# A change to a kernel

A Trainium2 kernel in raw Bass. Each change is traced through the code before it is run; then its result is given, and at the end why.

## The inputs

From the reference program:

~~~python
D_MODEL = 1024
BATCH = 1
SEQ = 512
DEPTH = 1
CHUNK = 64
A_HEADS = 8
A_HEAD_DIM = 64
A_WIDTH = A_HEADS * A_HEAD_DIM
A_LEFT_CHUNKS = 8
A_BAND = (A_LEFT_CHUNKS + 1) * CHUNK
REL_CLIP = 128
B_BLOCK = 128
B_GROUPS = 4
B_WIDTH = D_MODEL // 2
B_GROUP_DIM = B_WIDTH // B_GROUPS
C_WIDTH = D_MODEL // 2
C_BLOCKS = 8
C_BLOCK_DIM = C_WIDTH // C_BLOCKS
CONV_WIDTH = 4
LRU_C = 8.0
N_BRANCH = 3
IN_COLS = 3 * A_WIDTH + 2 * B_WIDTH + 2 * C_WIDTH + N_BRANCH * D_MODEL
N_GROUPS = 4
EXPERTS_PER_GROUP = 4
N_EXPERTS = N_GROUPS * EXPERTS_PER_GROUP
TOP_K = 2
D_EXPERT = D_MODEL // 2
EPS = 1e-6
kernel_name = 'hybrid_streaming_gated_trunk'
~~~

The reference program's inputs, by name, type and shape:

~~~text
x: float32 [1, 512, 1024]
norm1_g: float32 [1, 1024]
w_in: float32 [1, 1024, 6656]
b_gate: float32 [1, 3, 1024]
rel_bias: float32 [1, 8, 257]
sgu_norm_g: float32 [1, 512]
sgu_w: float32 [1, 4, 128, 128]
sgu_b: float32 [1, 4, 128]
conv_w: float32 [1, 4, 512]
conv_b: float32 [1, 512]
rg_wa: float32 [1, 8, 64, 64]
rg_ba: float32 [1, 512]
rg_wx: float32 [1, 8, 64, 64]
rg_bx: float32 [1, 512]
rg_lambda: float32 [1, 512]
w_branch: float32 [1, 3, 512, 1024]
w_out: float32 [1, 1024, 1024]
norm2_g: float32 [1, 1024]
router_grp_w: float32 [1, 1024, 4]
router_grp_b: float32 [1, 4]
router_exp_w: float32 [1, 1024, 16]
router_exp_b: float32 [1, 16]
exp_w_gate: float32 [1, 16, 1024, 512]
exp_w_up: float32 [1, 16, 1024, 512]
exp_w_down: float32 [1, 16, 512, 1024]
final_norm_g: float32 [1024]
~~~

## The kernel

This version passes the check below. Parts that the changes do not touch are left out, as marked.

~~~python
from collections import namedtuple
from contextlib import ExitStack
import concourse.bass as bass
from concourse import mybir
F32 = mybir.dt.float32
F32R = mybir.dt.float32r
BF16 = mybir.dt.bfloat16
I32 = mybir.dt.int32
ALU = mybir.AluOpType
ACT = mybir.ActivationFunctionType
AX = mybir.AxisListType
P = 128
TOK = 512
NT = TOK // P
D = 1024
KD = D // P
AW = 512
HEADS = 8
DH = AW // HEADS
CHUNK = 64
NPAIR = AW // P
CLIP = 128
LRU_C = 8.0
CONV = 4
NG = 4
EPG = 4
NE = NG * EPG
DE = D // 2
EPS = 1e-6
NEG = -1e30
Q0, K0, V0, U0, SV0, XG0, XR0, GL0 = (AW * i for i in range(8))
HI_SLOTS = 4
RAW_MIX = 4
AHEAD = 3
PER_PAIR = 5
PER_OUT = 9
B_SV = 0
B_V = 4
B_PAIR = 8
B_GATE = B_PAIR + PER_PAIR * NPAIR
B_OUT = B_GATE + PER_OUT * NPAIR
B_EXP = B_OUT + 8
PER_TILE = 12
PAIRED = 14
XR, KK, QQ, UU, XG = range(PER_PAIR)
BRANCH_ORDER = (2, 1, 0)
PAR_LAM, PAR_CB, PAR_BA, PAR_BX, PAR_CW, PAR_GATE = (NPAIR * n for n in (0, 1, 2, 3, 4, 8))
N_PAR = PAR_GATE + 3 * KD
OVER = 7
MAX_TILES = NE + OVER
SLOT_TILES = MAX_TILES + 1
def on_pool(r):
    return r < 4 or r % 3 == 1
LO_DVE_0 = 32
def pool_before(r):
    return sum(on_pool(x) for x in range(r))
def build(nc, a, out):
    slots = nc.dram_tensor("slots", [SLOT_TILES * P, D], F32, kind="Internal").ap()
    toep = nc.dram_tensor("toep", [HEADS, P, 3 * P], F32, kind="Internal").ap()
# ... lines 60 to 62 left out
    w_g, w_u, w_d = a["exp_w_gate"][0], a["exp_w_up"][0], a["exp_w_down"][0]
    ctx = ExitStack()
    with ctx:
        def sem(name):
            return ctx.enter_context(nc.semaphore(name))
        def psum(name, shape, dt=F32):
            return ctx.enter_context(nc.psum_tensor(name, shape, dt))
        def sb(stack, name, shape, dt=F32):
            return stack.enter_context(nc.sbuf_tensor(name, shape, dt))
        raw = sb(ctx, "raw", [P, 6, 1024])
        w_hi = sb(ctx, "w_hi", [P, HI_SLOTS, 1024], F32R)
        w_lo = sb(ctx, "w_lo", [P, HI_SLOTS, 1024], F32R)
        ident = sb(ctx, "ident", [P, P])
        tile_table = sb(ctx, "tile_table", [P, 32], I32)
        stat = sb(ctx, "stat", [P, 8, NT])
        minus_half = sb(ctx, "minus_half", [P, 1])
        w_first = sb(ctx, "w_first", [P, 2, NT])
        slot_idx = sb(ctx, "slot_idx", [P, 2 * NT], I32)
        par = sb(ctx, "par", [P, N_PAR])
        chan = sb(ctx, "chan", [P, 8, NPAIR])
        att = sb(ctx, "att", [P, 2, 4])
        macc = sb(ctx, "macc", [P, 2, TOK])
        AREA_A, AREA_B = 30 * 256, 34 * 256
        with ExitStack() as s0:
            sb(s0, "pad_a0", [P, AREA_A + AREA_B])
            x0 = sb(s0, "x0", [P, NT, D])
            x0_sq = sb(s0, "x0_sq", [P, D])
            g1_rows = sb(s0, "g1_rows", [P, D])
        with ExitStack() as s1:
            v_rows = sb(s1, "v_rows", [P, NT, AW])
            bias = sb(s1, "bias", [P, HEADS, 2 * P])
            qT = sb(s1, "qT", [P, 2, TOK])
            kT = sb(s1, "kT", [P, 2, TOK])
            probs = sb(s1, "probs", [P, 2, TOK])
            probsT = sb(s1, "probsT", [P, TOK])
            sv_rows = sb(s1, "sv_rows", [P, NT, AW])
            sgu_wT = sb(s1, "sgu_wT", [P, 4, P])
# ... lines 100 to 102 left out
            wx_diag = sb(s1, "wx_diag", [P, NPAIR, P])
            xrT = sb(s1, "xrT", [P, CONV - 1 + TOK])
            conv = sb(s1, "conv", [P, TOK])
            rgate = sb(s1, "rgate", [P, TOK])
            igate = sb(s1, "igate", [P, TOK])
            decay = sb(s1, "decay", [P, TOK])
            gx = sb(s1, "gx", [P, TOK])
            gu = sb(s1, "gu", [P, TOK])
            sb(s1, "pad_b1", [P, AREA_B - (NT * AW + 4 * P + 4 * P + AW + 2 * NPAIR * P + CONV - 1 + 7 * TOK)])
# ... lines 112 to 138 left out
            raw_c = sb(s2, "raw_c", [P, 4, 1024])
        with ExitStack() as s3:
            sb(s3, "pad_a3", [P, AREA_A])
            raw_mg = sb(s3, "raw_mg", [P, 8, 1024])
        gate_buf = raw[:, 4:6, :].rearrange("p a (b n) -> p (a b) n", n=TOK)
        def turned_x(t):
            return ps[:, 2 * t:2 * t + 2, :].rearrange("p a (b n) -> p (a b) n", n=P)
        def macc_of(k):
            return gate_buf[:, 3, :] if k % 2 == 0 else macc[:, 0, :]
        def y_lo(t):
            return raw_mg[:, t, :]
        def y_hi(t):
            return raw_mg[:, 4 + t, :] if t < 3 else raw[:, 0, :]
        ps = psum("ps", [P, 8, 512])
        S = {n: sem(n) for n in (
            "x0_sq_done x0_stat x0_rstd x0_norm x0_turned xn_hi_done xn_done "
            "hi_act lo_pool lo_dve w_used taken "
            "ident_done consts_pool consts_dve zero_done zeros_stored "
            "g1_in chan_in diag_in sgu_in relb_in toep_rev toep_out bias_in bias_done route_in g2_in "
            "sgu_raw sguT_ps sguT_done mask_done sv_sq sv_stat sv_rstd sv_done sp_exp sp_done conv_done gates_ps gates_done "
            "decay_done mult_in mult_done u_done c_mid b_mid ch bh c_ready b_ready mix_ps "
            "scores_ps biased exped normed probsT_ps probsT_done out_ps a_hi a_ready "
            "gate_ready wb_taken macc_done mg_hi_done mg_done x_again x2_ps x2_done x2_sq x2_stat x2_rstd xn2_done "
            "xn2T_ps xn2T_done logits_ps gexp_in gexp_done eexp_done picked counts_ps routed scattered tab "
# ... lines 163 to 172 left out
        EVEN, ODD = (even_buf, even_in), (odd_buf, odd_in)
        def raw_buf(b):
            return raw[:, b % RAW_MIX, :] if b < B_EXP else even_buf[b - B_EXP]
        def landed(eng, b):
            if b < B_EXP:
                eng.wait_ge(raw_in[b % RAW_MIX], 16 * (b // RAW_MIX + 1))
            else:
                eng.wait_ge(even_in[b - B_EXP], 16)
        x_even, x_odd, y_even, y_odd = (xn2[:, n, :] for n in range(4))
        At = namedtuple("At", "i here here_count then then_count x x_in x_count y y_free y_count")
        def at_even(q):
            return At(2 * q, EVEN, 16 * q + 16, ODD, 16 * q + 16, x_odd, S["x_odd_in"], 16 * q + 16,
                      y_odd, S["y_odd_stored"], 16 * q)
        def at_odd(q):
            return At(2 * q + 1, ODD, 16 * q + 16, EVEN, 16 * q + 32, x_even, S["x_even_in"], 16 * q + 32,
                      y_even, S["y_even_stored"], 16 * q + 16)
        def at_last(n):
            count = 16 * (PAIRED // 2)
            return At(n + (PAIRED - 1), EVEN, n * 16 + count, EVEN, n * 16 + (count + 16),
                      x_even, S["x_even_in"], n * 16 + (count + 16), y_tile[:, :], S["y_last_stored"], n * 16)
        def loop_block(i, r):
            return i * PER_TILE + (B_EXP + 8 + r - PER_TILE)
        def place(at, r):
            (bufs, sems), count = (at.here, at.here_count) if r < PER_TILE else (at.then, at.then_count)
            return bufs[r % PER_TILE], sems[r % PER_TILE], count
        POOL_TILE = pool_before(8 + PER_TILE) - pool_before(8)
        DVE_TILE = PER_TILE - POOL_TILE
        def lo_wait(eng, b):
            if b < B_EXP:
                eng.wait_ge(S["lo_pool"], b + 1)
            elif on_pool(b - B_EXP):
                eng.wait_ge(S["lo_pool"], B_EXP + pool_before(b - B_EXP + 1))
            else:
                eng.wait_ge(S["lo_dve"], LO_DVE_0 + b - B_EXP + 1 - pool_before(b - B_EXP + 1))
        def lo_wait_loop(eng, i, r):
            tile = r // PER_TILE
            c = 8 + r % PER_TILE
            if on_pool(c):
                eng.wait_ge(S["lo_pool"], i * POOL_TILE + (B_EXP + pool_before(c + 1) + (tile - 1) * POOL_TILE))
            else:
                eng.wait_ge(S["lo_dve"],
                            i * DVE_TILE + (LO_DVE_0 + c + 1 - pool_before(c + 1) + (tile - 1) * DVE_TILE))
        def split_hi(b):
            landed(nc.scalar, b)
            if b >= HI_SLOTS:
                nc.scalar.wait_ge(S["w_used"], b - HI_SLOTS + 1)
            nc.scalar.activation(w_hi[:, b % HI_SLOTS, :], raw_buf(b), ACT.Copy)\
                .then_inc(S["hi_act"], 1)
        def split_hi_loop(at, r):
            buf, landed_in, count = place(at, r)
            nc.scalar.wait_ge(landed_in, count)
            nc.scalar.wait_ge(S["w_used"], loop_block(at.i, r) - (HI_SLOTS - 1))
            nc.scalar.activation(w_hi[:, (8 + r) % HI_SLOTS, :], buf, ACT.Copy).then_inc(S["hi_act"], 1)
        def split_lo(eng, b):
            eng.wait_ge(S["hi_act"], b + 1)
            eng.tensor_tensor(w_lo[:, b % HI_SLOTS, :], raw_buf(b),
                              w_hi[:, b % HI_SLOTS, :].bitcast(F32), ALU.subtract)\
               .then_inc(S["lo_pool"] if b < B_EXP or on_pool(b - B_EXP) else S["lo_dve"], 1)
        def split_lo_loop(eng, at, r):
            eng.wait_ge(S["hi_act"], loop_block(at.i, r) + 1)
            eng.tensor_tensor(w_lo[:, (8 + r) % HI_SLOTS, :], place(at, r)[0],
                              w_hi[:, (8 + r) % HI_SLOTS, :].bitcast(F32), ALU.subtract)\
               .then_inc(S["lo_pool"] if on_pool(8 + r) else S["lo_dve"], 1)
        def pair_block(j, r):
            return B_PAIR + PER_PAIR * j + r
        def out_block(m, r):
            return B_GATE + PER_OUT * m + r
        block = ctx.enter_context(nc.Block())
        @block.sync
        def _(sp):
            def rows2(w, k0, c0):
                return w[k0 * P:(k0 + 2) * P, c0:c0 + 512].rearrange("(k p) n -> p k n", p=P)
            def load(b, src, n_k):
                if b >= RAW_MIX:
                    lo_wait(sp, b - RAW_MIX)
                sp.dma_start(raw_buf(b).rearrange("p (k n) -> p k n", k=n_k), src).then_inc(raw_in[b % RAW_MIX], 16)
            def load_block(places, r, src):
                bufs, sems = places
                sp.dma_start(bufs[r].rearrange("p (k n) -> p k n", k=2), src).then_inc(sems[r], 16)
            def tile_source(e, before, r):
                if r < 4:
                    return rows2(w_g[e], 2 * r, 0)
                if r < 8:
                    return rows2(w_u[e], 2 * (r - 4), 0)
                return rows2(w_d[before], 2 * (r % 2), 512 * ((r - 8) // 2))
# ... lines 258 to 263 left out
            def cols(c0):
                return w_in[:, c0:c0 + P].rearrange("(k p) n -> p k n", p=P)
# ... lines 266 to 299 left out
            sp.wait_ge(S["logits_ps"], NT)
            def load_rows(k, dst, landed_in, turned):
                if turned is not None:
                    sp.wait_ge(S["xT_ps"], turned)
                sp.dma_start(dst, slots[bass.ds(k * P, P), :]).then_inc(landed_in, 16)
            def rows_after(i, places):
                if places is EVEN:
                    load_rows(i + 1, x_odd, S["x_odd_in"], i)
                else:
                    load_rows(i + 1, x_even, S["x_even_in"], i)
            def load_tile(i, places, tiles_back, e, before):
                for r in range(PER_TILE):
                    if r == 8:
                        if tiles_back == 1 or isinstance(i, int) and i >= PAIRED:
                            load_rows(i + 1, x_even, S["x_even_in"], i + 1)
                        else:
                            rows_after(i, places)
                    lo_wait_loop(sp, i, r - tiles_back * PER_TILE)
                    load_block(places, r, tile_source(e, before, r))
# ... lines 319 to 348 left out
        def _(pool):
# ... lines 350 to 361 left out
            pool.wait_ge(S["toep_rev"], 2)
            pool.dma_start(toep, probs[0:HEADS, 0, 0:3 * P].unsqueeze(1).to_broadcast([HEADS, P, 3 * P])).then_inc(S["toep_out"], 16)
            pool.wait_ge(S["toep_out"], 16)
            pool.dma_start(bias[:, :, :], bass.AP(toep.tensor, P - 1, [[3 * P - 1, P], [3 * P * P, HEADS], [1, 2 * P]]))\
                .then_inc(S["bias_in"], 16)
            pool.memset(gate_buf[:, 0:2, :], 0.0).then_inc(S["zero_done"], 1)
            for b in range(AHEAD, B_PAIR + AHEAD):
                split_lo(pool, b)
                if b == AHEAD + 1:
                    pool.wait_ge(S["bias_in"], 16)
                    pool.memset(bias[0:CHUNK, :, 3 * CHUNK:4 * CHUNK], NEG).then_inc(S["bias_done"], 1)
                    pool.wait_ge(S["sguT_done"], 1)
                    pool.affine_select(out=sgu_wT[:, :, :], in_=sgu_wT[:, :, :], compare_op=ALU.is_ge, fill=0.0,
# ... lines 375 to 406 left out
            for t in range(NT):
                for k in range(2):
                    pool.indirect_dma_start(
                        slots, bass.IndirectOffsetOnAxis(ap=slot_idx[:, 2 * t + k:2 * t + k + 1], axis=0),
                        xn2[:, t, :], None).then_inc(S["scattered"], 16)
            for r in range(AHEAD, 8 + AHEAD):
                if r < 8:
# ... lines 414 to 418 left out
            def tile(at):
                for r in range(PER_TILE):
                    if on_pool(8 + r + AHEAD):
                        split_lo_loop(pool, at, r + AHEAD)
# ... lines 423 to 431 left out
            if on_pool(8 + AHEAD):
                split_lo_loop(pool, at_last(n_last), AHEAD)
            def gather(k, dst, t):
                pool.indirect_dma_start(
                    dst, None, slots,
                    bass.IndirectOffsetOnAxis(ap=slot_idx[:, 2 * t + k:2 * t + k + 1], axis=0))\
                    .then_inc(got_in[k][t], 16)
# ... lines 439 to 449 left out
        def _(act):
            act.dma_start(g1_rows[:, :], a["norm1_g"][0:1, :].broadcast_to([P, D])).then_inc(S["g1_in"], 16)
            act.dma_start(probs[0:HEADS, 1, 0:2 * CLIP + 1], a["rel_bias"][0]).then_inc(S["relb_in"], 16)
            act.dma_start(sgu_g_sb[:, :], a["sgu_norm_g"][0:1, :].broadcast_to([P, AW])).then_inc(S["sgu_in"], 16)
            act.dma_start(sgu_b_sb[:, :, :].rearrange("p g t -> p (g t)"),
# ... lines 455 to 479 left out
            act.wait_ge(S["sp_exp"], 1)
            act.activation(chan[:, 1, :], chan[:, 0, :], ACT.Exp, scale=-1.0).then_inc(S["sp_exp"], 1)
            for b in range(B_SV, B_V):
                split_hi(b + AHEAD)
# ... lines 484 to 489 left out
            for t in range(NT):
                act.wait_ge(S["taken"], t + 1)
                if t > 0:
                    act.wait_ge(S["sv_sq"], t)
                else:
                    act.wait_ge(S["sguT_done"], 1)
                act.activation(gx[:, :], sv_rows[:, t, :], ACT.Square, accum_out=stat[:, 2, t:t + 1])\
                   .then_inc(S["sv_sq"], 1)
            act.wait_ge(S["w_used"], B_PAIR)
            for t in range(NT):
                act.activation(v_rows[:, t, :], ps[:, 4 + t, :], ACT.Copy).then_inc(S["taken"], 1)
            def exps(n):
                w = P * (n % NT + 1)
                act.wait_ge(S["biased"], n + 1)
                act.activation(probs[:, n % 2, 0:w], probs[:, n % 2, 0:w], ACT.Exp, bias=att[:, n % 2, 0:1],
                               accum_out=att[:, n % 2, 1:2]).then_inc(S["exped"], 1)
            def take_probsT(n):
                w = P * (n % NT + 1)
                act.wait_ge(S["probsT_ps"], n + 1)
                if n >= 1:
                    act.wait_ge(S["out_ps"], n)
                act.activation(probsT[:, 0:w], ps[:, 6, 0:w], ACT.Copy).then_inc(S["probsT_done"], 1)
            def attention(jp, u):
                if 3 <= u < 11:
                    take_probsT(8 * jp + u - 3)
                if u < 8:
                    exps(8 * jp + u)
            def a_out_hi(jp):
                act.wait_ge(S["out_ps"], 8 * (jp + 1))
                act.activation(br_hi[:, 0, jp, :], ps[:, 7, :], ACT.Copy).then_inc(S["a_hi"], 1)
            def take(b, dst, func):
                act.wait_ge(S["w_used"], b + 1)
                act.activation(dst, ps[:, b % 2, :], func).then_inc(S["taken"], 1)
            def c_hi(j):
                act.wait_ge(S["c_mid"], j + 1)
                act.activation(br_hi[:, 2, j, :], gx[:, :], ACT.Copy).then_inc(S["ch"], 1)
            def b_hi(j):
                act.wait_ge(S["b_mid"], j + 1)
                act.activation(br_hi[:, 1, j, :], gu[:, :], ACT.Copy).then_inc(S["bh"], 1)
            for j in range(NPAIR):
                for r in range(PER_PAIR):
                    b = pair_block(j, r)
                    split_hi(b + AHEAD)
                    if r == XR and j > 0:
                        if j > 1:
                            act.wait_ge(S["c_ready"], j - 1)
# ... lines 536 to 577 left out
            def gate(m, o, c):
                g = 6 * m + 2 * o + c
                br = BRANCH_ORDER[o]
                act.wait_ge(S["w_used"], out_block(m, 3 * o + c) + 1)
                if g >= 3:
                    act.wait_ge(S["wb_taken"], g - 2)
                else:
                    act.wait_ge(S["zeros_stored"], 16 * SLOT_TILES)
                act.activation(gate_buf[:, g % 3, :], ps[:, c, :], ACT.Sigmoid,
                               bias=par[:, PAR_GATE + KD * br + 2 * m + c:PAR_GATE + KD * br + 2 * m + c + 1]).then_inc(S["gate_ready"], 1)
            def mg_hi_part(k):
                act.wait_ge(S["macc_done"], k + 1)
                act.activation(mg_hi[:, k, :], macc_of(k), ACT.Copy).then_inc(S["mg_hi_done"], 1)
            for m in range(NPAIR):
                n = 0
                for r in range(PER_OUT):
                    b = out_block(m, r)
                    split_hi(b + AHEAD)
                    if m == 0 and r == 0:
                        act.wait_ge(S["c_ready"], NPAIR - 1)
                        take(b - 1, gx[:, :], ACT.Gelu_apprx_tanh)
                    if r > 0 and (r - 1) % 3 < 2:
                        gate(m, (r - 1) // 3, (r - 1) % 3)
                    if m == 0:
                        for _ in range(2 if r % 3 == 2 else 3):
                            if n < 11:
                                attention(NPAIR - 1, n)
                            n += 1
                        if r == 1:
                            c_hi(NPAIR - 1)
                            b_hi(NPAIR - 1)
                        if r == 5:
                            a_out_hi(NPAIR - 1)
                    if r == 0 and m > 0:
                        for c in range(2):
                            mg_hi_part(2 * (m - 1) + c)
# ... lines 614 to 646 left out
            act.wait_ge(S["gexp_in"], 1)
            act.activation(route[:, 4, 0:4 * NG], route[:, 3, 0:4 * NG], ACT.Exp).then_inc(S["gexp_done"], 1)
            act.wait_ge(S["gexp_in"], 2)
            act.activation(route[:, 12, :], route[:, 11, :], ACT.Exp).then_inc(S["eexp_done"], 1)
            def xT_hi_part(n):
                act.wait_ge(S["xT_ps"], n)
                act.activation(xT_hi[:, :, :].rearrange("p k n -> p (k n)"),
                               ps[:, 3:5, :].rearrange("p a n -> p (a n)"), ACT.Copy)\
                   .then_inc(S["xT_hi_done"], 1)
            def silu_part(used):
                act.wait_ge(S["w_used"], used)
                act.activation(silu[:, :], ps[:, 0, :], ACT.Silu).then_inc(S["silu_done"], 1)
            def hT_hi_part(n):
                act.wait_ge(S["hT_ps"], n)
                act.activation(hT_hi[:, :, :].rearrange("p k n -> p (k n)"), ps[:, 2, :], ACT.Copy)\
                   .then_inc(S["hT_hi_done"], 1)
            def y_part(used, at):
                n = at.i
                act.wait_ge(S["w_used"], used)
                act.wait_ge(at.y_free, at.y_count)
                act.activation(at.y[:, 0:512], ps[:, 5, :], ACT.Copy).then_inc(S["y_act"], 1)
                act.wait_ge(S["y_act"], n + 1)
                act.wait_ge(S["y_dve"], n + 1)
                act.dma_start(slots[bass.ds((n - 1) * P, P), :], at.y).then_inc(at.y_free, 16)
# ... lines 671 to 684 left out
            def tile(at):
                i = at.i
                for r in range(PER_TILE):
                    split_hi_loop(at, r + AHEAD)
                    if r == 4:
                        act.wait_ge(S["hid_done"], i)
                        silu_part(loop_block(i, 4))
                    if r == 5:
                        hT_hi_part(i)
                    if r == 9:
                        xT_hi_part(i + 2)
                y_part(loop_block(i, PER_TILE), at)
# ... lines 697 to 721 left out
        def _(pe):
            def three(dst, hi_l, lo_l, hi_r, lo_r, start, stop):
                pe.matmul(dst, hi_l, hi_r, start=start, stop=False)
                pe.matmul(dst, hi_l, lo_r, start=False, stop=False)
                return pe.matmul(dst, lo_l, hi_r, start=False, stop=stop)
            def w(b, part):
                return (w_hi, w_lo)[part][:, b % HI_SLOTS, :]
# ... lines 729 to 741 left out
            def rows_block(b, kp, lhs_hi, lhs_lo, bank):
                lo_wait(pe, b)
                for t in range(NT):
                    for kk in range(2):
                        k = 2 * kp + kk
                        mm = three(ps[:, bank + t, :], lhs_hi[:, k, t * P:(t + 1) * P],
                                   lhs_lo[:, k, t * P:(t + 1) * P],
                                   w(b, 0)[:, kk * 512:(kk + 1) * 512], w(b, 1)[:, kk * 512:(kk + 1) * 512],
                                   k == 0, k == KD - 1)
                mm.then_inc(S["w_used"], 1)
# ... lines 752 to 756 left out
            def cols_piece(b, bank, ks):
                for k in ks:
                    mm = three(ps[:, bank, :], w(b, 0)[:, k * P:(k + 1) * P], w(b, 1)[:, k * P:(k + 1) * P],
                               xn_hi[:, k, :], xn_lo[:, k, :], k == 0, k == KD - 1)
                if ks[-1] == KD - 1:
                    mm.then_inc(S["w_used"], 1)
            PIECES = ((0, 1, 2), (3, 4, 5), (6, 7))
            def scores(n):
                jp, u = n // 8, n % 8
                h, i = u // NT, u % NT
                hp = slice(DH * h, DH * (h + 1))
                if n == 0:
                    pe.wait_ge(S["taken"], 8)
                if u == 0:
                    pe.wait_ge(S["taken"], pair_block(jp, QQ) + 1)
                if n >= 2:
                    pe.wait_ge(S["biased"], n - 1)
                pe.matmul(ps[:, 4 + n % 2, 0:(i + 1) * P], qT[hp, jp % 2, i * P:(i + 1) * P],
                          kT[hp, jp % 2, 0:(i + 1) * P], start=True, stop=True).then_inc(S["scores_ps"], 1)
            def turn_probs(n):
                i = n % NT
                pe.wait_ge(S["normed"], n + 1)
                if n >= 1:
                    pe.wait_ge(S["probsT_done"], n)
                for kt in range(i + 1):
                    mm = pe.transpose(ps[:, 6, kt * P:(kt + 1) * P], probs[:, n % 2, kt * P:(kt + 1) * P],
                                      ident[:, :])
                mm.then_inc(S["probsT_ps"], 1)
            def times_v(n):
                jp, u = n // 8, n % 8
                h, i = u // NT, u % NT
                pe.wait_ge(S["probsT_done"], n + 1)
                if u == 0 and jp > 0:
                    pe.wait_ge(S["a_ready"], jp)
                for kt in range(i + 1):
                    mm = pe.matmul(ps[DH * h:DH * (h + 1), 7, i * P:(i + 1) * P],
                                   v_rows[:, kt, (2 * jp + h) * DH:(2 * jp + h + 1) * DH],
                                   probsT[:, kt * P:(kt + 1) * P], start=(kt == 0), stop=(kt == i))
                mm.then_inc(S["out_ps"], 1)
            def attention(jp, u):
                if u < 8:
                    scores(8 * jp + u)
                if 3 <= u < 11:
                    times_v(8 * jp + u - 3)
                if 2 <= u < 10:
                    turn_probs(8 * jp + u - 2)
            for j in range(NPAIR):
                for r in range(PER_PAIR):
                    b = pair_block(j, r)
                    lo_wait(pe, b)
                    pe.wait_ge(S["taken"], b - 1 if b >= B_PAIR + 2 else 4)
                    for piece, ks in enumerate(PIECES):
                        cols_piece(b, b % 2, ks)
                        if j > 0:
                            attention(j - 1, 3 * r + piece)
                        if r == QQ and piece == 2:
                            pe.wait_ge(S["conv_done"], j + 1)
                            pe.wait_ge(S["diag_in"], 64)
                            if j > 0:
                                pe.wait_ge(S["b_mid"], j)
                            pe.matmul(ps[:, 2, :], wa_diag[:, j, :], conv[:, :], start=True, stop=True)\
                              .then_inc(S["gates_ps"], 1)
                            pe.matmul(ps[:, 3, :], wx_diag[:, j, :], conv[:, :], start=True, stop=True)\
                              .then_inc(S["gates_ps"], 1)
                        if r == XG and piece == 0:
                            pe.wait_ge(S["gates_done"], 2 * j + 2)
                            pe.wait_ge(S["sv_done"], NT)
                            pe.wait_ge(S["mask_done"], 1)
                            for n in range(NT):
                                mm = pe.matmul(ps[:, 2, n * P:(n + 1) * P], sv_rows[:, n, j * P:(j + 1) * P],
                                               sgu_wT[:, j, :], start=True, stop=True)
                            mm.then_inc(S["mix_ps"], 1)
            for m in range(NPAIR):
                n = 0
                for r in range(PER_OUT):
# ... lines 832 to 834 left out
                    lo_wait(pe, b)
                    if c < 2:
                        g = 6 * m + 2 * o + c
                        if g < 2:
                            pe.wait_ge(S["taken"], B_GATE - 1 + c)
                        else:
                            pe.wait_ge(S["gate_ready"], g - 1)
                        for ks in PIECES:
                            cols_piece(b, c, ks)
                            if m == 0 and n < 11:
                                attention(NPAIR - 1, n)
                            n += 1
                    else:
                        pe.wait_ge(S[("a_ready", "b_ready", "c_ready")[br]], NPAIR)
                        for c in range(2):
                            g = 6 * m + 2 * o + c
                            if g >= 2:
                                pe.wait_ge(S["wb_taken"], g - 1)
                            else:
                                pe.wait_ge(S["b_mid"], NPAIR)
                            for k in range(NPAIR):
                                at = k * 2 * P + c * P
                                mm = three(ps[:, 2 + c, :], w(b, 0)[:, at:at + P], w(b, 1)[:, at:at + P],
                                           br_hi[:, br, k, :], br_lo[:, br, k, :], k == 0, k == NPAIR - 1)
                            if c == 1:
                                mm.then_inc(S["w_used"], 1)
                            if m == 0 and n < 11:
                                attention(NPAIR - 1, n)
                            n += 1
            for kp in range(4):
                pe.wait_ge(S["mg_done"], 2 * kp + 2)
                rows_block(B_OUT + kp, kp, mg_hi, mg_lo, 4)
            def logits(t):
                if t == 0:
                    pe.wait_ge(S["route_in"], 80)
                pe.wait_ge(S["xn2T_done"], t + 1)
                for k in range(KD):
                    mm = pe.matmul(ps[:, 0, t * 32:t * 32 + NG + NE], xn2T[:, t % 2, k * P:(k + 1) * P],
                                   router_w[:, k, :], start=(k == 0), stop=(k == KD - 1))
                mm.then_inc(S["logits_ps"], 1)
            def turn_xn2(t):
                pe.wait_ge(S["xn2_done"], t + 1)
                if t >= 2:
                    pe.wait_ge(S["xn2T_done"], t - 1)
                for k in range(KD):
                    mm = pe.transpose(ps[:, 4 + 2 * (t % 2) + k // 4, (k % 4) * P:(k % 4 + 1) * P],
                                      xn2[:, t, k * P:(k + 1) * P], ident[:, :])
                mm.then_inc(S["xn2T_ps"], 1)
# ... lines 883 to 913 left out
            def turn_x(rows, landed_in, count):
                pe.wait_ge(landed_in, count)
                for k in range(KD):
                    mm = pe.transpose(ps[:, 3 + k // 4, (k % 4) * P:(k % 4 + 1) * P],
                                      rows[:, k * P:(k + 1) * P], ident[:, :])
                mm.then_inc(S["xT_ps"], 1)
            def turn_h(n):
                pe.wait_ge(S["hid_done"], n)
                for k in range(DE // P):
                    mm = pe.transpose(ps[:, 2, k * P:(k + 1) * P], hid[:, k * P:(k + 1) * P], ident[:, :])
                mm.then_inc(S["hT_ps"], 1)
            def expert_block(slot, bank, k0, n_k, hi, lo):
                for kk in range(2):
                    k = k0 + kk
                    mm = three(ps[:, bank, :], hi[:, k, :], lo[:, k, :],
                               w_hi[:, slot, kk * 512:(kk + 1) * 512], w_lo[:, slot, kk * 512:(kk + 1) * 512],
                               k == 0, k == n_k - 1)
                mm.then_inc(S["w_used"], 1)
# ... lines 932 to 971 left out
        def _(dve):
            chained = [0]
            def link(ins):
                chained[0] += 1
                ins.then_inc(S["dve_chain"], 1)
                dve.wait_ge(S["dve_chain"], chained[0])
# ... lines 978 to 1007 left out
            link(dve.tensor_scalar(mag, lam, -1.0, None, ALU.mult))
            dve.tensor_tensor(mag, lam, mag, ALU.max).then_inc(S["sp_exp"], 1)
            dve.wait_ge(S["sp_exp"], 2)
            link(dve.tensor_scalar(s2, e1, 2.0, None, ALU.add))
# ... lines 1012 to 1016 left out
            for n in range(terms - 2, -1, -1):
                link(dve.tensor_tensor(acc, acc, s2, ALU.mult))
                link(dve.tensor_scalar(acc, acc, 1.0 / (2 * n + 1), None, ALU.add))
            link(dve.tensor_tensor(acc, acc, s1, ALU.mult))
            link(dve.tensor_scalar(mag, lam, -1.0, 0.0, ALU.mult, ALU.max))
            link(dve.scalar_tensor_tensor(out=acc, in0=acc, scalar=2.0, in1=mag, op0=ALU.mult, op1=ALU.add))
            dve.tensor_scalar(chan[:, 2, :], acc, LRU_C, None, ALU.mult).then_inc(S["sp_done"], 1)
            link(dve.tensor_scalar(chan[:, 3, :], acc, -LRU_C, None, ALU.mult))
            link(dve.memset(xrT[:, 0:CONV - 1], 0.0))
            dve.wait_ge(S["sgu_in"], 32)
            for t in range(NT):
                dve.wait_ge(S["sv_sq"], t + 1)
                dve.tensor_scalar(stat[:, 2, t:t + 1], stat[:, 2, t:t + 1], 1.0 / AW, EPS, ALU.mult, ALU.add)\
                   .then_inc(S["sv_stat"], 1)
            for t in range(NT):
                dve.wait_ge(S["sv_rstd"], t + 1)
                dve.scalar_tensor_tensor(out=sv_rows[:, t, :], in0=sv_rows[:, t, :],
                                         scalar=stat[:, 3, t:t + 1], in1=sgu_g_sb[:, :],
                                         op0=ALU.mult, op1=ALU.mult).then_inc(S["sv_done"], 1)
            def bias_and_max(n):
                h, i = n // NT, n % NT
                w, buf = P * (i + 1), n % 2
                dve.wait_ge(S["scores_ps"], n + 1)
                if n == 0:
                    dve.wait_ge(S["bias_done"], 1)
                if n >= 2:
                    dve.wait_ge(S["probsT_ps"], n - 1)
                near = min(2, i + 1) * P
                if w > near:
                    link(dve.tensor_scalar(probs[:, buf, 0:w - near], ps[:, 4 + buf, 0:w - near], DH ** -0.5,
                                           bias[:, h, 0:1], ALU.mult, ALU.add))
                link(dve.scalar_tensor_tensor(out=probs[:, buf, w - near:w], in0=ps[:, 4 + buf, w - near:w],
                                              scalar=DH ** -0.5, in1=bias[:, h, 2 * P - near:],
                                              op0=ALU.mult, op1=ALU.add))
                dve.tensor_reduce(att[:, buf, 0:1], probs[:, buf, 0:w], AX.X, ALU.max, negate=True)\
                   .then_inc(S["biased"], 1)
            def normalise(n):
                w = P * (n % NT + 1)
                dve.wait_ge(S["exped"], n + 1)
                link(dve.reciprocal(att[:, n % 2, 2:3], att[:, n % 2, 1:2]))
                dve.tensor_scalar(probs[:, n % 2, 0:w], probs[:, n % 2, 0:w], att[:, n % 2, 2:3], None,
                                  ALU.mult).then_inc(S["normed"], 1)
            def attention(jp, u):
                if u < 8:
                    bias_and_max(8 * jp + u)
                    normalise(8 * jp + u)
            def a_out_lo(jp):
                dve.wait_ge(S["a_hi"], jp + 1)
                dve.tensor_tensor(br_lo[:, 0, jp, :], ps[:, 7, :], br_hi[:, 0, jp, :].bitcast(F32),
                                  ALU.subtract).then_inc(S["a_ready"], 1)
            def convolve(j, step):
                if step == 0:
                    dve.wait_ge(S["taken"], pair_block(j, XR) + 1)
                    if j > 0:
                        dve.wait_ge(S["c_mid"], j)
                    link(dve.tensor_scalar(conv[:, :], xrT[:, 0:TOK], par[:, PAR_CW + j:PAR_CW + j + 1], None,
                                           ALU.mult))
                elif step < CONV:
                    at = PAR_CW + NPAIR * step + j
                    link(dve.scalar_tensor_tensor(out=conv[:, :], in0=xrT[:, step:step + TOK],
                                                  scalar=par[:, at:at + 1], in1=conv[:, :],
                                                  op0=ALU.mult, op1=ALU.add))
                else:
                    dve.tensor_scalar(conv[:, :], conv[:, :], par[:, PAR_CB + j:PAR_CB + j + 1], None, ALU.add)\
                       .then_inc(S["conv_done"], 1)
            def recurrence_in(j):
                dve.wait_ge(S["gates_done"], 2 * j + 2)
                link(dve.tensor_tensor(igate[:, :], igate[:, :], conv[:, :], ALU.mult))
                dve.wait_ge(S["decay_done"], 2 * j + 2)
                link(dve.tensor_tensor(conv[:, :], decay[:, :], decay[:, :], ALU.mult))
                link(dve.scalar_tensor_tensor(out=rgate[:, :], in0=conv[:, :], scalar=1.0, in1=rgate[:, :],
                                              op0=ALU.add, op1=ALU.mult))
                dve.tensor_scalar(rgate[:, :], rgate[:, :], 0.0, None, ALU.max).then_inc(S["mult_in"], 1)
            def recurrence(j):
                dve.wait_ge(S["mult_done"], j + 1)
                link(dve.tensor_tensor(igate[:, :], igate[:, :], rgate[:, :], ALU.mult))
                link(dve.tensor_tensor_scan(out=conv[:, :], data0=decay[:, :], data1=igate[:, :], initial=0.0,
                                            op0=ALU.mult, op1=ALU.add))
            def c_out(j):
                dve.wait_ge(S["taken"], pair_block(j, XG) + 1)
                dve.tensor_tensor(gx[:, :], gx[:, :], conv[:, :], ALU.mult).then_inc(S["c_mid"], 1)
            def b_out(j):
                dve.wait_ge(S["mix_ps"], j + 1)
                dve.wait_ge(S["u_done"], j + 1)
                link(dve.tensor_tensor(rgate[:, :].rearrange("p (n t) -> p n t", n=NT),
                                       ps[:, 2, :].rearrange("p (n t) -> p n t", n=NT),
                                       sgu_b_sb[:, j, :].unsqueeze(1).to_broadcast([P, NT, P]), ALU.add))
                dve.tensor_tensor(gu[:, :], gu[:, :], rgate[:, :], ALU.mult).then_inc(S["b_mid"], 1)
            def lo_parts(j):
                dve.wait_ge(S["ch"], j + 1)
                dve.tensor_tensor(br_lo[:, 2, j, :], gx[:, :], br_hi[:, 2, j, :].bitcast(F32), ALU.subtract)\
                   .then_inc(S["c_ready"], 1)
                dve.wait_ge(S["bh"], j + 1)
                dve.tensor_tensor(br_lo[:, 1, j, :], gu[:, :], br_hi[:, 1, j, :].bitcast(F32), ALU.subtract)\
                   .then_inc(S["b_ready"], 1)
# ... lines 1112 to 1130 left out
            def gated(m, o, c):
                g = 6 * m + 2 * o + c
                k = 2 * m + c
                dve.wait_ge(S["w_used"], out_block(m, 3 * o + 2) + 1)
                dve.wait_ge(S["gate_ready"], g + 1)
                if o == 0:
                    if m > 0:
                        dve.wait_ge(S["mg_done"], k - 1)
                    dve.tensor_tensor(macc_of(k), ps[:, 2 + c, :], gate_buf[:, g % 3, :], ALU.mult)\
                       .then_inc(S["wb_taken"], 1)
                    return
                dve.tensor_tensor(macc[:, 1, :], ps[:, 2 + c, :], gate_buf[:, g % 3, :], ALU.mult)\
                   .then_inc(S["wb_taken"], 1)
                dve.wait_ge(S["wb_taken"], g + 1)
                add = dve.tensor_tensor(macc_of(k), macc_of(k), macc[:, 1, :], ALU.add)
                if o == 2:
                    add.then_inc(S["macc_done"], 1)
                    dve.wait_ge(S["macc_done"], k + 1)
                else:
                    link(add)
            def mg_lo_part(k):
                dve.wait_ge(S["mg_hi_done"], k + 1)
                dve.tensor_tensor(mg_lo[:, k, :], macc_of(k), mg_hi[:, k, :].bitcast(F32), ALU.subtract)\
                   .then_inc(S["mg_done"], 1)
            for m in range(NPAIR):
                n = 0
                for r in range(PER_OUT):
                    if m == 0 and r == 0:
                        c_out(NPAIR - 1)
                    if r % 3 == 0 and r > 0:
                        for c in range(2):
                            gated(m, r // 3 - 1, c)
                    if m == 0:
                        for _ in range(2 if r % 3 == 2 else 3):
                            if n < 8:
                                attention(NPAIR - 1, n)
                            n += 1
                        if r == 1:
                            lo_parts(NPAIR - 1)
                        if r == 5:
                            a_out_lo(NPAIR - 1)
                for c in range(2):
                    gated(m, 2, c)
                for c in range(2):
# ... lines 1175 to 1181 left out
            for t in range(NT):
                if t < NT - 1:
                    dve.wait_ge(S["x2_ps"], t + 1)
                else:
                    dve.wait_ge(S["w_used"], B_EXP)
                dve.tensor_tensor(x_rows[:, t, 512:1024], ps[:, t, :], x_rows[:, t, 512:1024], ALU.add)\
# ... lines 1188 to 1195 left out
            def row(n, *shape):
                size = 1
                for x in shape:
                    size *= x
                flat = route[:, n:n + 2, :].rearrange("p a b -> p (a b)")[:, 0:size] if size > NT * NE \
                    else route[:, n, 0:size]
                if len(shape) == 2:
                    return flat.rearrange("p (a b) -> p a b", a=shape[0])
                if len(shape) == 3:
                    return flat.rearrange("p (a b c) -> p a b c", a=shape[0], b=shape[1])
                return flat
            def spread(x, *shape):
                return x.unsqueeze(2).to_broadcast([P, *shape])
            def first_of(dst, x, best, weight, scratch, top, n):
                link(dve.tensor_tensor(scratch, x, spread(best, NT, n), ALU.is_equal))
                link(dve.tensor_tensor(scratch, scratch, weight, ALU.mult))
                link(dve.tensor_reduce(top, scratch, AX.X, ALU.max))
                link(dve.tensor_tensor(dst, scratch, spread(top, NT, n), ALU.is_equal))
            def four(n):
                return route[:, 2, NT * n:NT * (n + 1)]
# ... lines 1216 to 1296 left out
            def xT_lo_part(n):
                dve.wait_ge(S["xT_hi_done"], n)
                dve.tensor_tensor(xT_lo[:, :, :].rearrange("p k n -> p (k n)"),
                                  ps[:, 3:5, :].rearrange("p a n -> p (a n)"),
                                  xT_hi[:, :, :].rearrange("p k n -> p (k n)").bitcast(F32), ALU.subtract)\
                   .then_inc(S["xT_done"], 1)
            def hT_lo_part(n):
                dve.wait_ge(S["hT_hi_done"], n)
                dve.tensor_tensor(hT_lo[:, :, :].rearrange("p k n -> p (k n)"), ps[:, 2, :],
                                  hT_hi[:, :, :].rearrange("p k n -> p (k n)").bitcast(F32), ALU.subtract)\
                   .then_inc(S["hT_done"], 1)
            def hidden(used, n):
                dve.wait_ge(S["w_used"], used)
                dve.wait_ge(S["silu_done"], n)
                dve.tensor_tensor(hid[:, :], silu[:, :], ps[:, 1, :], ALU.mult).then_inc(S["hid_done"], 1)
# ... lines 1312 to 1355 left out
            def last_mean(t):
                dve.wait_ge(S["y_sq"], t + 1)
                dve.tensor_scalar(stat[:, 6, t:t + 1], stat[:, 6, t:t + 1], 1.0 / D, EPS, ALU.mult, ALU.add)\
                   .then_inc(S["y_stat"], 1)
            def last_norm(t):
                dve.wait_ge(S["y_rstd"], t + 1)
                dve.scalar_tensor_tensor(out=y_lo(t), in0=y_lo(t), scalar=stat[:, 7, t:t + 1],
                                         in1=gf_rows[:, :], op0=ALU.mult, op1=ALU.mult)\
                   .then_inc(S["y_norm"], 1)
# ... lines 1365 to 1376 left out
_INS = ("x", "norm1_g", "w_in", "b_gate", "rel_bias", "sgu_norm_g", "sgu_w", "sgu_b", "conv_w", "conv_b",
        "rg_wa", "rg_ba", "rg_wx", "rg_bx", "rg_lambda", "w_branch", "w_out", "norm2_g", "router_grp_w",
        "router_grp_b", "router_exp_w", "router_exp_b", "exp_w_gate", "exp_w_up", "exp_w_down", "final_norm_g")
def kernel(**inputs):
# ... lines 1381 to 1385 left out
    for name in _INS:
        x = np.ascontiguousarray(inputs[name])
        arrays[f"in_{name}"] = x
        args[name] = nc.dram_tensor(f"in_{name}", x.shape, mybir.dt.from_np(x.dtype), kind="ExternalInput").ap()
    out = nc.dram_tensor("out", (1, TOK, D), F32, kind="ExternalOutput").ap()
# ... lines 1391 to 1394 left out
~~~

## The check

Each version is built for the chip and then run in the instruction-level simulator with its race detector on. The run must end, and the outputs must be finite and agree with the reference within bounds. A version can fail by a data race, a semaphore race, a deadlock, NaN or inf, wrong values, a read of memory that it has not written, or a refusal by the build. The simulator fills memory that was never written with NaN and refuses most reads of bytes that still belong to an earlier tile.

## Change 1, to the kernel above

~~~diff
--- before.py
+++ after.py
@@ -80,7 +80,8 @@
         slot_idx = sb(ctx, "slot_idx", [P, 2 * NT], I32)
         par = sb(ctx, "par", [P, N_PAR])
         chan = sb(ctx, "chan", [P, 8, NPAIR])
-        att = sb(ctx, "att", [P, 2, 4])
+        att = sb(ctx, "att", [P, 3, 4])
+        probs_third = sb(ctx, "probs_third", [P, TOK])
         macc = sb(ctx, "macc", [P, 2, TOK])
         AREA_A, AREA_B = 30 * 256, 34 * 256
         with ExitStack() as s0:
@@ -145,6 +146,8 @@
             return ps[:, 2 * t:2 * t + 2, :].rearrange("p a (b n) -> p (a b) n", n=P)
         def macc_of(k):
             return gate_buf[:, 3, :] if k % 2 == 0 else macc[:, 0, :]
+        def probs_of(n):
+            return probs_third[:, :] if n % 3 == 2 else probs[:, n % 3, :]
         def y_lo(t):
             return raw_mg[:, t, :]
         def y_hi(t):
@@ -501,8 +504,8 @@
             def exps(n):
                 w = P * (n % NT + 1)
                 act.wait_ge(S["biased"], n + 1)
-                act.activation(probs[:, n % 2, 0:w], probs[:, n % 2, 0:w], ACT.Exp, bias=att[:, n % 2, 0:1],
-                               accum_out=att[:, n % 2, 1:2]).then_inc(S["exped"], 1)
+                act.activation(probs_of(n)[:, 0:w], probs_of(n)[:, 0:w], ACT.Exp, bias=att[:, n % 3, 0:1],
+                               accum_out=att[:, n % 3, 1:2]).then_inc(S["exped"], 1)
             def take_probsT(n):
                 w = P * (n % NT + 1)
                 act.wait_ge(S["probsT_ps"], n + 1)
@@ -510,8 +513,8 @@
                     act.wait_ge(S["out_ps"], n)
                 act.activation(probsT[:, 0:w], ps[:, 6, 0:w], ACT.Copy).then_inc(S["probsT_done"], 1)
             def attention(jp, u):
-                if 3 <= u < 11:
-                    take_probsT(8 * jp + u - 3)
+                if 4 <= u < 12:
+                    take_probsT(8 * jp + u - 4)
                 if u < 8:
                     exps(8 * jp + u)
             def a_out_hi(jp):
@@ -600,7 +603,7 @@
                         gate(m, (r - 1) // 3, (r - 1) % 3)
                     if m == 0:
                         for _ in range(2 if r % 3 == 2 else 3):
-                            if n < 11:
+                            if n < 12:
                                 attention(NPAIR - 1, n)
                             n += 1
                         if r == 1:
@@ -779,7 +782,7 @@
                 if n >= 1:
                     pe.wait_ge(S["probsT_done"], n)
                 for kt in range(i + 1):
-                    mm = pe.transpose(ps[:, 6, kt * P:(kt + 1) * P], probs[:, n % 2, kt * P:(kt + 1) * P],
+                    mm = pe.transpose(ps[:, 6, kt * P:(kt + 1) * P], probs_of(n)[:, kt * P:(kt + 1) * P],
                                       ident[:, :])
                 mm.then_inc(S["probsT_ps"], 1)
             def times_v(n):
@@ -796,10 +799,10 @@
             def attention(jp, u):
                 if u < 8:
                     scores(8 * jp + u)
+                if 4 <= u < 12:
+                    times_v(8 * jp + u - 4)
                 if 3 <= u < 11:
-                    times_v(8 * jp + u - 3)
-                if 2 <= u < 10:
-                    turn_probs(8 * jp + u - 2)
+                    turn_probs(8 * jp + u - 3)
             for j in range(NPAIR):
                 for r in range(PER_PAIR):
                     b = pair_block(j, r)
@@ -841,7 +844,7 @@
                             pe.wait_ge(S["gate_ready"], g - 1)
                         for ks in PIECES:
                             cols_piece(b, c, ks)
-                            if m == 0 and n < 11:
+                            if m == 0 and n < 12:
                                 attention(NPAIR - 1, n)
                             n += 1
                     else:
@@ -858,7 +861,7 @@
                                            br_hi[:, br, k, :], br_lo[:, br, k, :], k == 0, k == NPAIR - 1)
                             if c == 1:
                                 mm.then_inc(S["w_used"], 1)
-                            if m == 0 and n < 11:
+                            if m == 0 and n < 12:
                                 attention(NPAIR - 1, n)
                             n += 1
             for kp in range(4):
@@ -1035,31 +1038,32 @@
                                          op0=ALU.mult, op1=ALU.mult).then_inc(S["sv_done"], 1)
             def bias_and_max(n):
                 h, i = n // NT, n % NT
-                w, buf = P * (i + 1), n % 2
+                w, buf, dst = P * (i + 1), n % 2, probs_of(n)
                 dve.wait_ge(S["scores_ps"], n + 1)
                 if n == 0:
                     dve.wait_ge(S["bias_done"], 1)
-                if n >= 2:
-                    dve.wait_ge(S["probsT_ps"], n - 1)
+                if n >= 3:
+                    dve.wait_ge(S["probsT_ps"], n - 2)
                 near = min(2, i + 1) * P
                 if w > near:
-                    link(dve.tensor_scalar(probs[:, buf, 0:w - near], ps[:, 4 + buf, 0:w - near], DH ** -0.5,
+                    link(dve.tensor_scalar(dst[:, 0:w - near], ps[:, 4 + buf, 0:w - near], DH ** -0.5,
                                            bias[:, h, 0:1], ALU.mult, ALU.add))
-                link(dve.scalar_tensor_tensor(out=probs[:, buf, w - near:w], in0=ps[:, 4 + buf, w - near:w],
+                link(dve.scalar_tensor_tensor(out=dst[:, w - near:w], in0=ps[:, 4 + buf, w - near:w],
                                               scalar=DH ** -0.5, in1=bias[:, h, 2 * P - near:],
                                               op0=ALU.mult, op1=ALU.add))
-                dve.tensor_reduce(att[:, buf, 0:1], probs[:, buf, 0:w], AX.X, ALU.max, negate=True)\
+                dve.tensor_reduce(att[:, n % 3, 0:1], dst[:, 0:w], AX.X, ALU.max, negate=True)\
                    .then_inc(S["biased"], 1)
             def normalise(n):
                 w = P * (n % NT + 1)
                 dve.wait_ge(S["exped"], n + 1)
-                link(dve.reciprocal(att[:, n % 2, 2:3], att[:, n % 2, 1:2]))
-                dve.tensor_scalar(probs[:, n % 2, 0:w], probs[:, n % 2, 0:w], att[:, n % 2, 2:3], None,
+                link(dve.reciprocal(att[:, n % 3, 2:3], att[:, n % 3, 1:2]))
+                dve.tensor_scalar(probs_of(n)[:, 0:w], probs_of(n)[:, 0:w], att[:, n % 3, 2:3], None,
                                   ALU.mult).then_inc(S["normed"], 1)
             def attention(jp, u):
                 if u < 8:
                     bias_and_max(8 * jp + u)
-                    normalise(8 * jp + u)
+                if 1 <= u < 9:
+                    normalise(8 * jp + u - 1)
             def a_out_lo(jp):
                 dve.wait_ge(S["a_hi"], jp + 1)
                 dve.tensor_tensor(br_lo[:, 0, jp, :], ps[:, 7, :], br_hi[:, 0, jp, :].bitcast(F32),
@@ -1162,7 +1166,7 @@
                             gated(m, r // 3 - 1, c)
                     if m == 0:
                         for _ in range(2 if r % 3 == 2 else 3):
-                            if n < 8:
+                            if n < 9:
                                 attention(NPAIR - 1, n)
                             n += 1
                         if r == 1:
~~~

### Trace

1. Hunks in order.
   - Allocation: `att` grows from [P,2,4] to [P,3,4], and `probs_third` [P,512] F32 is new, both on `ctx`.
   - `probs_of(n)`: `probs_third` when n%3 is 2, otherwise `probs[:, n % 3, :]`.
   - ACT `exps`: the buffer and `att` index move to n%3. ACT `attention`: `take_probsT` goes from lag 3 to lag 4. The m=0 bound goes to 12.
   - PE `turn_probs`: source is `probs_of(n)`. PE `attention`: `times_v` at lag 4, `turn_probs` at lag 3, m=0 bounds 12.
   - DVE `bias_and_max`: writes `probs_of(n)` and `att[n%3]`, keeps bank 4+n%2, and waits `probsT_ps` n-2 from n=3. `normalise` moves to lag 1, m=0 bound 9.

2. Space. Growth is 2048+16 bytes per partition.
   - Printed `ctx` tensors before the change: raw 24576, w_hi and w_lo 32768, ident 512, tile_table 128, stat 128, minus_half 4, w_first 32, slot_idx 32, par 56*4=224, chan 128, att 32, macc 4096, giving 62660. The two areas add 30720+34816=65536.
   - `xn_hi`/`xn_lo` and `br_hi`/`br_lo` are used together, and their indices imply about 32768+49152. That gives about 210116 before and 212180 after.
   - The Trainium skill gives about 208 KiB usable, so about 600 bytes remain. Several allocations (lines 112 to 138) are left out, so the total cannot be confirmed. This stays a residual risk.
   - Does `probs_third` alias a phase buffer? It is on `ctx`, before the `s0` and `s1` stacks, so no.

3. Buffer reuse. Which earlier reader of `probs_of(n)` can still be active when `bias_and_max(n)` writes?
   - n=0 uses probs 0, n=1 uses probs 1, n=2 uses third, n=3 uses probs 0. For n=3, `dve.wait_ge(S["probsT_ps"], n - 2)` waits for 1, reached by the last transpose of turn 0.
   - n=17 (third) waits 15, meaning turn 14 is complete, and 14%3=2. n=31 (probs 1) waits 29, meaning turn 28, and 28%3=1. All close.
   - n=2 has no wait, but its buffer and `att` row are fresh. It writes columns 0:384 (near=256, then 0:128), and `tensor_reduce` reads just 0:384. n=5 uses w=256, n=11 uses w=512; each consumer slices the same w, so no unwritten byte is read.

4. Initial users of `probs`. `probs[0:HEADS, 0, ...]` feeds the toep DMA and row 1 holds `rel_bias`. n=0 still waits `bias_done`, which Pool posts after `bias_in`, itself after `toep_out` and `toep_rev`. n=1 follows on DVE behind that wait. Closed.

5. `att` columns.
   - Column 0: reduce(n) overwrites what exps(n-3) read; DVE waited `exped` n-2 in normalise(n-3), which precedes bias(n) in the new order (slot n-2). Closed.
   - Column 1: exps(n) writes after `biased` n+1. The reciprocal of n-3 was linked through `dve_chain` before that reduce was issued. Closed.
   - Column 2: reciprocal(n) overwrites what the scaling of n-3 read. That scaling posted `normed`, PE waited on it in turn n-3, and DVE waited `probsT_ps` n-2. Closed.
   - The new neighbours, reduce(n) then reciprocal(n-1), touch different rows. The same-engine read of column 2 keeps its `link`, and the bias pieces feeding the reduce keep theirs.

6. In-place data. exps(n) waits for `biased` n+1, normalise(n) waits for `exped` n+1, turn n waits for `normed` n+1. With bias(n+1) now issued between, is any buffer shared? n+1 and n differ mod 3. Each semaphore still has one producer in n order, so the counts mean the same.

7. PSUM.
   - Banks 4/5: scores(n) waits `biased` n-1, meaning reduce(n-2), which follows the linked reads of bank 4+n%2. Delayed normalisation does not read PSUM.
   - Bank 6: turn n waits `probsT_done` n, after ACT's copy n-1. Copy n waits `probsT_ps` n+1.
   - `probsT`: copy n waits `out_ps` n, so times_v(n-1) is finished.
   - Bank 7: times_v at u=0 still waits `a_ready` jp; ACT reads it after `out_ps` 8(jp+1). No collision within a bank.

8. Slot deadlock. Take slot u in the middle, u=5 of pair 0.
   - PE: scores(5) waits `biased` 4 (DVE slot 3). times_v(1) waits `probsT_done` 2, from ACT slot 5's copy of 1. turn 2 waits `normed` 3, DVE slot 3's normalise(2).
   - ACT slot 5: copy 1 waits `probsT_ps` 2, PE slot 4's turn 1, and `out_ps` 1, PE slot 4's times_v(0). exps(5) waits `biased` 6.
   - DVE slot 5: bias(5) waits `scores_ps` 6 and `probsT_ps` 3, turn 2 in PE slot 5. That turn depends on ACT slot 5's copy, ahead of exps(5), and ACT's preceding exps(4) needs DVE slot 4. No cycle. normalise(4) needs ACT slot 4.
   - First slots: PE slot 3 does turn 0, slot 4 times_v(0) then turn 1; turn 1 needs `probsT_done` 1, ACT slot 4's first copy. Fine.

9. Drain of a pair. The last items are normalise(7) in DVE slot 8, turn 7 in PE slot 10, copy 7 and times_v(7) in slot 11. PE's main loop passes `3 * r + piece`, up to 14, so 11 lands at r=3, piece 2. The ACT and DVE main-loop calls (lines 536 to 577, 1112 to 1130) are left out. If those calls were bounded at 8 on DVE or 11 on ACT, the tail would be lost; the printed lines do not show such a bound. `a_out_hi` in those loops must also follow ACT slot 11, equally unseen.

10. Last pair, m=0. Slots per r are 3,3,2,3,3: r=0 has 0-2, r=1 has 3-5, r=2 has 6-7, r=3 has 8-10, r=4 begins with 11.
    - DVE r=3 first runs `gated(0,0,c)` before normalise(31). Could that wait on PE work that needs normalise(31)? It waits for `w_used` of out block 2, which PE posts before attention slot 7, and `gate_ready` 2, posted by ACT in r=2 before its slots 6 and 7. PE slot 6 needs `normed` 28, given at DVE slot 4. No cycle.
    - ACT slot 7 exps(31) needs `biased` 32, DVE slot 7 in r=2; that needs `probsT_ps` 29, PE slot 7's turn 28, whose `normed` 29 came at DVE slot 5.
    - PE slot 10's turn 31 needs `normed` 32 from DVE slot 8. PE slot 11 in r=4 waits first for `gate_ready` 2, already present. ACT r=4 gate g=2 waits for `w_used` of block 3, posted before PE's slot-10 attention, then copy 31 waits `probsT_ps` 32.
    - `a_out_hi` and `a_out_lo` are at r=5, after slot 11. PE needs `a_ready` 4 only at r=8. Closed.

11. Operand legality. Transposes read SBUF F32 at base partition 0, as `probs_third` starts at partition 0. DVE has one PSUM input per op, and SBUF inputs all start in quadrant 0. Shapes [P,w] match on both branches of `probs_of`.

12. Weighing. No fault follows from printed lines. The riskiest access is bias(n) overwriting the buffer of n-3, closed by `dve.wait_ge(S["probsT_ps"], n - 2)`. The remaining doubts are the narrow SBUF total and the unseen main-loop calls. The forecast is a pass.

Verdict before the run: it passes the check (chance of passing: 84 in 100).

### Result

The version passed the check.

## Why change 1 passed

A near version deadlocked:

~~~text
DeadlockException: Deadlock detected!
simulate(): machine quiescent with 18 timeline(s) still parked — deadlock:
  core 0 I-1536: parked on SemWait { wait: SyncWait { sync_type: semaphore, id: 156, ant_name: Some("probsT_ps"), wait_mode: sem_ge_imm, wait_value: Some(32), wait_reg: None }, receive_overhead_ns: 4 }
  core 0 I-158: parked on SemWait { wait: SyncWait { sync_type: semaphore, id: 108, ant_name: Some("lo_pool"), wait_mode: sem_ge_imm, wait_value: Some(37), wait_reg: None }, receive_overhead_ns: 0 }
[cut]
~~~

From that version to this one:

~~~diff
--- before.py
+++ after.py
@@ -1167,5 +1167,5 @@
                     if m == 0:
                         for _ in range(2 if r % 3 == 2 else 3):
-                            if n < 8:
+                            if n < 9:
                                 attention(NPAIR - 1, n)
                             n += 1
~~~

The easiest place to break was the tail of the last pair. DVE `attention` now runs `normalise(8 * jp + u - 1)` under `if 1 <= u < 9`, so `normalise(31)` exists only if the m=0 loop calls it with u=8. `if n < 9:` admits that call.

The near version kept `if n < 8:`, so `normed` stopped at 31. PE's `turn_probs(31)` waits `normed` 32, so its transposes never post `probsT_ps` 32. The message shows a wait on `probsT_ps` 32, which is what `take_probsT(31)` asks for on ACT (engine likely).

ACT meets that copy at slot 11, in r=4, after `split_hi` of block 35. Block 36 is never split, so `lo_pool` stays at 36. The parked wait for 37 is likely SP's `lo_wait(sp, b - RAW_MIX)` for block 40.

The rule comes from the code: every awaited count needs its increment issued. Before the change `normalise` ran in the same slot as `bias_and_max`, so bound 8 was enough. The three-buffer reuse is kept by `dve.wait_ge(S["probsT_ps"], n - 2)`: bias 31 waits 29, which is turn 28, the previous user of the same buffer. The near run kept that wait, so it does not show what happens without it. Neither version was run on a chip.

The trace in hindsight. The forecast was right. Step 10 decided it: it placed `normalise(31)` at DVE slot 8 in r=3, and turn 31, needing `normed` 32, at PE slot 10. Step 9 had named the loss if DVE were "bounded at 8", though for the unseen main loop; the near run shows it for the printed m=0 loop. Step 2 rested on inferred sizes for `xn_hi`, `xn_lo`, `br_hi` and `br_lo`, and on left-out allocations; the build shows that the kernel fits, not that about 600 bytes remain. Step 9 rested on left-out main-loop calls; the completed run settles that they carry the tail. The last weighing named buffer reuse riskiest, while the near run points to the loop bound.

To carry over. When a pipeline stage moves one slot later, check every caller's loop bound on that engine, including the separate loop for the last group, and confirm that the final item's increment is still issued for the engines that wait on it.
